# Mixer tail and chunk scan: retention gate product on GpSimd, retention output and first state product issued earlier on TensorE, the LRU 1+tanh term on ScalarE

A Trainium2 kernel in raw Bass, reviewed for correctness before it was run.

## The reference

~~~python
import jax, jax.numpy as jnp
from jax import lax
import numpy as np
D_MODEL = 1024
BATCH = 1
SEQ = 512
DEPTH = 2
DEC_BATCH = 8
DEC_SEQ = 1
PAST_LEN = 4096
PAGE_SIZE = 128
D_MIX = 2 * D_MODEL
CONV_WIDTH = 4
CHUNK = 64
NORM_EPS = 1e-6
SSD_WIDTH = D_MIX // 2
SSD_HEAD_DIM = 64
SSD_HEADS = SSD_WIDTH // SSD_HEAD_DIM
SSD_GROUPS = 2
SSD_HPG = SSD_HEADS // SSD_GROUPS
SSD_STATE = 128
SSD_CONV_DIM = SSD_WIDTH + 2 * SSD_GROUPS * SSD_STATE
RET_WIDTH = D_MIX // 4
RET_HEADS = 4
RET_HEAD_DIM = RET_WIDTH // RET_HEADS
ROPE_BASE = 10000.0
LRU_WIDTH = D_MIX // 4
LRU_BLOCKS = 8
LRU_BLOCK_DIM = LRU_WIDTH // LRU_BLOCKS
LRU_C = 8.0
IN_WIDTH = SSD_WIDTH + SSD_CONV_DIM + SSD_HEADS + 4 * RET_WIDTH + 2 * LRU_WIDTH
PEER_KEYS = 128
PEER_EXPERTS = PEER_KEYS * PEER_KEYS
PEER_HEADS = 8
PEER_TOPK = 16
PEER_QUERY_DIM = 256
PEER_HALF = PEER_QUERY_DIM // 2
PEER_TOKEN_BLOCK = 256
kernel_name = 'hymba_ssd_retnet_rglru_peer_step'
def rmsnorm(x, w=None):
    xf = x.astype(jnp.float32)
    xf = xf * lax.rsqrt(jnp.mean(xf * xf, axis=-1, keepdims=True) + NORM_EPS)
    if w is not None:
        xf = xf * w.astype(jnp.float32)
    return xf
def causal_conv(x, buf, w, b):
    l = x.shape[1]
    xp = jnp.concatenate([buf.astype(x.dtype), x], axis=1)
    y = b.astype(x.dtype)
    for tap in range(CONV_WIDTH):
        y = y + xp[:, tap:tap + l] * w[tap]
    return y, xp[:, l:]
def rotary(x, pos):
    half = x.shape[-1] // 2
    inv = ROPE_BASE ** (-jnp.arange(half, dtype=jnp.float32) / half)
    ang = pos.astype(jnp.float32)[:, None] * inv[None, :]
    cos = jnp.cos(ang)[None, :, None, :]
    sin = jnp.sin(ang)[None, :, None, :]
    x1 = x[..., :half].astype(jnp.float32)
    x2 = x[..., half:].astype(jnp.float32)
    return jnp.concatenate([x1 * cos - x2 * sin, x1 * sin + x2 * cos], axis=-1).astype(x.dtype)
def pad_seq(a, pad):
    return jnp.pad(a, [(0, 0), (0, pad)] + [(0, 0)] * (a.ndim - 2))
def chunked_scan(q, k, v, log_a, s0):
    b, l = q.shape[:2]
    c = min(CHUNK, l)
    nc = -(-l // c)
    pad = nc * c - l
    q, k, v, log_a = (pad_seq(a, pad) for a in (q, k, v, log_a))
    split = lambda a: a.reshape((b, nc, c) + a.shape[2:])
    q, k, v = split(q), split(k), split(v)
    cum = jnp.cumsum(split(log_a.astype(jnp.float32)), axis=2)
    causal = jnp.tril(jnp.ones((c, c), bool))[None, None, :, :, None, None]
    seg = cum[:, :, :, None] - cum[:, :, None, :]
    decay = jnp.exp(jnp.where(causal, seg, -jnp.inf))
    scores = jnp.einsum('bzign,bzjgn->bzijg', q, k)
    y_intra = jnp.einsum('bzijgr,bzjgrp->bzigrp', scores[..., None] * decay, v)
    to_end = jnp.exp(cum[:, :, -1:] - cum)
    chunk_states = jnp.einsum('bzjgn,bzjgrp->bzgrnp', k, v * to_end[..., None])
    chunk_decay = jnp.exp(cum[:, :, -1])
    def carry(s, inp):
        cs, cd = inp
        return s * cd[..., None, None] + cs, s
    s_final, s_in = lax.scan(carry, s0.astype(jnp.float32),
                             (jnp.moveaxis(chunk_states, 1, 0), jnp.moveaxis(chunk_decay, 1, 0)))
    s_in = jnp.moveaxis(s_in, 0, 1)
    y_inter = jnp.einsum('bzign,bzgrnp->bzigrp', q, s_in) * jnp.exp(cum)[..., None]
    y = (y_intra + y_inter).reshape((b, nc * c) + v.shape[3:])[:, :l]
    return y, s_final
def ssd_group(z, xbc, dt, s0, buf, conv_w, conv_b, dt_bias, a_log, d_skip, norm_w):
    b, l, _ = z.shape
    xbc, new_buf = causal_conv(xbc, buf, conv_w, conv_b)
    xbc = jax.nn.silu(xbc)
    xs = xbc[..., :SSD_WIDTH].reshape(b, l, SSD_GROUPS, SSD_HPG, SSD_HEAD_DIM)
    bm = xbc[..., SSD_WIDTH:SSD_WIDTH + SSD_GROUPS * SSD_STATE].reshape(b, l, SSD_GROUPS, SSD_STATE)
    cm = xbc[..., SSD_WIDTH + SSD_GROUPS * SSD_STATE:].reshape(b, l, SSD_GROUPS, SSD_STATE)
    dt = jax.nn.softplus(dt.astype(jnp.float32) + dt_bias.astype(jnp.float32)).reshape(b, l, SSD_GROUPS, SSD_HPG)
    log_a = -dt * jnp.exp(a_log.astype(jnp.float32)).reshape(SSD_GROUPS, SSD_HPG)
    y, s = chunked_scan(cm, bm, xs * dt[..., None], log_a,
                        s0.reshape(b, SSD_GROUPS, SSD_HPG, SSD_STATE, SSD_HEAD_DIM))
    y = y + d_skip.astype(jnp.float32).reshape(SSD_GROUPS, SSD_HPG, 1) * xs
    y = rmsnorm(y.reshape(b, l, SSD_WIDTH) * jax.nn.silu(z.astype(jnp.float32)), norm_w)
    return y, s.reshape(b, SSD_HEADS, SSD_STATE, SSD_HEAD_DIM), new_buf
def retention_group(q, k, v, g, s0, pos):
    b, l, _ = q.shape
    q = rotary(q.reshape(b, l, RET_HEADS, RET_HEAD_DIM), pos)
    k = rotary(k.reshape(b, l, RET_HEADS, RET_HEAD_DIM), pos) * (RET_HEAD_DIM ** -0.5)
    v = v.reshape(b, l, RET_HEADS, 1, RET_HEAD_DIM)
    log_gamma = jnp.log(1.0 - jnp.exp2(-5.0 - jnp.arange(RET_HEADS, dtype=jnp.float32)))
    log_a = jnp.broadcast_to(log_gamma[:, None], (b, l, RET_HEADS, 1))
    y, s = chunked_scan(q, k, v, log_a, s0.reshape(b, RET_HEADS, 1, RET_HEAD_DIM, RET_HEAD_DIM))
    y = rmsnorm(y[:, :, :, 0]).reshape(b, l, RET_WIDTH) * jax.nn.silu(g.astype(jnp.float32))
    return y, s.reshape(b, RET_HEADS, RET_HEAD_DIM, RET_HEAD_DIM)
def lru_combine(left, right):
    a_l, b_l = left
    a_r, b_r = right
    return a_l * a_r, a_r * b_l + b_r
def rglru_group(gate, xr, h0, buf, conv_w, conv_b, wa, ba, wi, bi, lam):
    b, l, _ = xr.shape
    xr, new_buf = causal_conv(xr, buf, conv_w, conv_b)
    xb = xr.reshape(b, l, LRU_BLOCKS, LRU_BLOCK_DIM)
    r = jax.nn.sigmoid(jnp.einsum('blhi,hij->blhj', xb, wa).reshape(b, l, LRU_WIDTH) + ba).astype(jnp.float32)
    i = jax.nn.sigmoid(jnp.einsum('blhi,hij->blhj', xb, wi).reshape(b, l, LRU_WIDTH) + bi).astype(jnp.float32)
    log_a = -LRU_C * r * jax.nn.softplus(-lam.astype(jnp.float32))
    u = jnp.sqrt(-jnp.expm1(2.0 * log_a)) * (i * xr.astype(jnp.float32))
    a_cum, h = lax.associative_scan(lru_combine, (jnp.exp(log_a), u), axis=1)
    h = h + a_cum * h0.astype(jnp.float32)[:, None]
    y = h * jax.nn.gelu(gate.astype(jnp.float32), approximate=False)
    return y, h[:, -1], new_buf
def peer_ffn(x, wq, keys, u_tab, v_tab):
    b, l, d = x.shape
    t = b * l
    tb = min(PEER_TOKEN_BLOCK, t)
    nb = -(-t // tb)
    xt = jnp.pad(x.reshape(t, d), ((0, nb * tb - t), (0, 0))).reshape(nb, tb, d)
    def block(xb):
        q = (xb @ wq).reshape(tb, PEER_HEADS, 2, PEER_HALF)
        s = jnp.einsum('thcn,hckn->thck', q, keys).astype(jnp.float32)
        s_top, i_top = lax.top_k(s, PEER_TOPK)
        cand = s_top[:, :, 0, :, None] + s_top[:, :, 1, None, :]
        cidx = i_top[:, :, 0, :, None] * PEER_KEYS + i_top[:, :, 1, None, :]
        sc, sel = lax.top_k(cand.reshape(tb, PEER_HEADS, PEER_TOPK * PEER_TOPK), PEER_TOPK)
        idx = jnp.take_along_axis(cidx.reshape(tb, PEER_HEADS, PEER_TOPK * PEER_TOPK), sel, axis=-1)
        gate = jax.nn.softmax(sc, axis=-1).reshape(tb, PEER_HEADS * PEER_TOPK)
        idx = idx.reshape(tb, PEER_HEADS * PEER_TOPK)
        act = jax.nn.gelu(jnp.einsum('td,ted->te', xb, u_tab[idx]).astype(jnp.float32), approximate=False)
        return jnp.einsum('te,ted->td', (gate * act).astype(xb.dtype), v_tab[idx])
    y = lax.map(block, xt).reshape(nb * tb, d)[:t]
    return y.reshape(b, l, d)
def layer(x, pos, state, w):
    (n1, w_in, scw, scb, dtb, alog, dsk, snw, lcw, lcb, wa, ba, wi, bi, lam,
     w_out, n2, wq, keys, u_tab, v_tab) = w
    ssd_s, ssd_buf, ret_s, lru_h, lru_buf = state
    h = rmsnorm(x, n1).astype(x.dtype)
    sizes = [SSD_WIDTH, SSD_CONV_DIM, SSD_HEADS, RET_WIDTH, RET_WIDTH, RET_WIDTH, RET_WIDTH, LRU_WIDTH]
    z, xbc, dt, q, k, vr, g, gate, xr = jnp.split(h @ w_in, np.cumsum(sizes).tolist(), axis=-1)
    y_ssd, ssd_s, ssd_buf = ssd_group(z, xbc, dt, ssd_s, ssd_buf, scw, scb, dtb, alog, dsk, snw)
    y_ret, ret_s = retention_group(q, k, vr, g, ret_s, pos)
    y_lru, lru_h, lru_buf = rglru_group(gate, xr, lru_h, lru_buf, lcw, lcb, wa, ba, wi, bi, lam)
    mix = jnp.concatenate([y_ssd, y_ret, y_lru], axis=-1).astype(x.dtype)
    x = x + mix @ w_out
    x = x + peer_ffn(rmsnorm(x, n2).astype(x.dtype), wq, keys, u_tab, v_tab)
    new_state = tuple(s.astype(x.dtype) for s in (ssd_s, ssd_buf, ret_s, lru_h, lru_buf))
    return x, new_state
def setup_inputs(seed: int = 0) -> dict:
    key = jax.random.key(seed)
    ks = iter(jax.random.split(key, 40))
    nrm = lambda shape, scale: jax.random.normal(next(ks), shape, jnp.float32) * scale
    gain = lambda shape: 1.0 + nrm(shape, 0.01)
    dt0 = jnp.exp(jax.random.uniform(next(ks), (DEPTH, SSD_HEADS), jnp.float32, np.log(1e-3), np.log(1e-1)))
    a0 = jax.random.uniform(next(ks), (DEPTH, LRU_WIDTH), jnp.float32, 0.9, 0.999) ** (1.0 / LRU_C)
    return {
        'x_prompt': nrm((BATCH, SEQ, D_MODEL), 1.0),
        'x_sample': nrm((DEC_BATCH, DEC_SEQ, D_MODEL), 1.0),
        'state_ssd': nrm((DEPTH, DEC_BATCH, SSD_HEADS, SSD_STATE, SSD_HEAD_DIM), 0.5),
        'state_ssd_conv': nrm((DEPTH, DEC_BATCH, CONV_WIDTH - 1, SSD_CONV_DIM), 1.0),
        'state_ret': nrm((DEPTH, DEC_BATCH, RET_HEADS, RET_HEAD_DIM, RET_HEAD_DIM), 1.0),
        'state_lru': nrm((DEPTH, DEC_BATCH, LRU_WIDTH), 1.0),
        'state_lru_conv': nrm((DEPTH, DEC_BATCH, CONV_WIDTH - 1, LRU_WIDTH), 1.0),
        'norm1_w': gain((DEPTH, D_MODEL)),
        'w_in': nrm((DEPTH, D_MODEL, IN_WIDTH), D_MODEL ** -0.5),
        'ssd_conv_w': nrm((DEPTH, CONV_WIDTH, SSD_CONV_DIM), CONV_WIDTH ** -0.5),
        'ssd_conv_b': nrm((DEPTH, SSD_CONV_DIM), 0.01),
        'ssd_dt_bias': dt0 + jnp.log(-jnp.expm1(-dt0)),
        'ssd_a_log': jnp.log(jax.random.uniform(next(ks), (DEPTH, SSD_HEADS), jnp.float32, 1.0, 16.0)),
        'ssd_d': gain((DEPTH, SSD_HEADS)),
        'ssd_norm_w': gain((DEPTH, SSD_WIDTH)),
        'lru_conv_w': nrm((DEPTH, CONV_WIDTH, LRU_WIDTH), CONV_WIDTH ** -0.5),
        'lru_conv_b': nrm((DEPTH, LRU_WIDTH), 0.01),
        'lru_wa': nrm((DEPTH, LRU_BLOCKS, LRU_BLOCK_DIM, LRU_BLOCK_DIM), LRU_BLOCK_DIM ** -0.5),
        'lru_ba': nrm((DEPTH, LRU_WIDTH), 0.01),
        'lru_wi': nrm((DEPTH, LRU_BLOCKS, LRU_BLOCK_DIM, LRU_BLOCK_DIM), LRU_BLOCK_DIM ** -0.5),
        'lru_bi': nrm((DEPTH, LRU_WIDTH), 0.01),
        'lru_lambda': jnp.log(a0) - jnp.log1p(-a0),
        'w_out': nrm((DEPTH, D_MIX, D_MODEL), D_MIX ** -0.5),
        'norm2_w': gain((DEPTH, D_MODEL)),
        'peer_wq': nrm((DEPTH, D_MODEL, PEER_HEADS * PEER_QUERY_DIM), D_MODEL ** -0.5),
        'peer_keys': nrm((DEPTH, PEER_HEADS, 2, PEER_KEYS, PEER_HALF), PEER_HALF ** -0.5),
        'peer_u': nrm((DEPTH, PEER_EXPERTS, D_MODEL), D_MODEL ** -0.5),
        'peer_v': nrm((DEPTH, PEER_EXPERTS, D_MODEL), PEER_HEADS ** -0.5),
        'final_norm_w': gain((D_MODEL,)),
    }
def reference(x_prompt, x_sample, state_ssd, state_ssd_conv, state_ret, state_lru, state_lru_conv,
              norm1_w, w_in, ssd_conv_w, ssd_conv_b, ssd_dt_bias, ssd_a_log, ssd_d, ssd_norm_w,
              lru_conv_w, lru_conv_b, lru_wa, lru_ba, lru_wi, lru_bi, lru_lambda, w_out,
              norm2_w, peer_wq, peer_keys, peer_u, peer_v, final_norm_w):
    bp, lp, _ = x_prompt.shape
    act_dtype = x_prompt.dtype
    pos_p = jnp.arange(lp)
    pos_s = PAST_LEN + jnp.arange(x_sample.shape[1])
    zero_state = (jnp.zeros((bp, SSD_HEADS, SSD_STATE, SSD_HEAD_DIM), act_dtype),
                  jnp.zeros((bp, CONV_WIDTH - 1, SSD_CONV_DIM), act_dtype),
                  jnp.zeros((bp, RET_HEADS, RET_HEAD_DIM, RET_HEAD_DIM), act_dtype),
                  jnp.zeros((bp, LRU_WIDTH), act_dtype),
                  jnp.zeros((bp, CONV_WIDTH - 1, LRU_WIDTH), act_dtype))
    hp, hs = x_prompt, x_sample
    new_p, new_s = [], []
    for i in range(DEPTH):
        w = (norm1_w[i], w_in[i], ssd_conv_w[i], ssd_conv_b[i], ssd_dt_bias[i], ssd_a_log[i], ssd_d[i],
             ssd_norm_w[i], lru_conv_w[i], lru_conv_b[i], lru_wa[i], lru_ba[i], lru_wi[i], lru_bi[i],
             lru_lambda[i], w_out[i], norm2_w[i], peer_wq[i], peer_keys[i], peer_u[i], peer_v[i])
        hp, st_p = layer(hp, pos_p, zero_state, w)
        hs, st_s = layer(hs, pos_s, (state_ssd[i], state_ssd_conv[i], state_ret[i], state_lru[i],
                                     state_lru_conv[i]), w)
        new_p.append(st_p)
        new_s.append(st_s)
    y_prompt = rmsnorm(hp, final_norm_w).astype(act_dtype)
    y_sample = rmsnorm(hs, final_norm_w).astype(x_sample.dtype)
    stk = lambda states, j: jnp.stack([s[j] for s in states])
    return (y_prompt, y_sample,
            stk(new_p, 0), stk(new_p, 1), stk(new_p, 2), stk(new_p, 3), stk(new_p, 4),
            stk(new_s, 0), stk(new_s, 1), stk(new_s, 2), stk(new_s, 3), stk(new_s, 4))
_drawn_inputs = setup_inputs
def setup_inputs(seed=0):
    import zlib
    import numpy as np
    out = dict(_drawn_inputs(seed))
    spreads = {}
    factors = {'ssd_d': 3.237, 'lru_ba': 8.0, 'lru_bi': 6.641, 'final_norm_w': 5.481}
    for name, (base, spread) in spreads.items():
        noise = np.random.default_rng([zlib.crc32(name.encode()), seed]).standard_normal(out[name].shape)
        drawn = base * np.exp(spread * noise) if base else spread * noise
        out[name] = __import__('jax').numpy.asarray(drawn.astype(out[name].dtype))
    for name, factor in factors.items():
        out[name] = (out[name] * factor).astype(out[name].dtype)
    return out
~~~

## The kernel before

This version passed the check below.

Parts that the change does not touch are left out, as marked.

~~~python
from contextlib import ExitStack
import numpy as np
import concourse.bass as bass
from concourse import mybir
F32 = mybir.dt.float32
U32 = mybir.dt.uint32
ACT = mybir.ActivationFunctionType
ALU = mybir.AluOpType
AX = mybir.AxisListType
DEPTH, D, SEQ, NS = 2, 1024, 512, 8
T = SEQ + NS
HALF = T // 2
PAST = 4096
EPS = 1e-6
KT = D // 128
H_SSD, P_SSD, N_SSD = 16, 64, 128
H_RET, D_RET = 4, 128
KEYS, H_PEER, TOPK = 128, 8, 16
HC = 2 * H_PEER
SLOTS = H_PEER * TOPK
CH = 128
NCH = SEQ // CH
XBC, XR, KV, Q, Z, G, GATE = 0, 12, 16, 24, 28, 36, 40
NT = 44
Y_SSD, Y_RET, MIX = 16, 24, 28
UNITS = NT + 16 + 16
RING = 4
TILES_L = 1 + NT + 8 + 16
TT = T // 5
NB, BT = 13, T // 13
QUADS = BT // 4
GRP = 4
NG = KEYS // GRP
EARLY = NG // 2
TILE_PAIR = 2 * (BT // 4)
AB = BT
C_N1, C_N2, C_CW, C_CB, C_D, C_NW, C_BA, C_BI, C_LAM, NCOL = 0, 8, 16, 80, 96, 104, 112, 116, 120, 124
K_COS, K_SIN, K_PERM, K_ID, K_MASK, K_DM, K_GAM, K_TE, K_IOTA, K_ONE, K_FW, NCST = np.cumsum(
    [0, T, T, 128, 128, 128, 4 * CH, 4 * CH, 4, 128, 128, 8]).tolist()
CHEAD = 16
GAMMA_CH = [float((1.0 - 2.0 ** (-5 - h)) ** CH) for h in range(H_RET)]
GAMMA = [float(1.0 - 2.0 ** (-5 - h)) for h in range(H_RET)]
SCALE = D_RET ** -0.5
def decoder_step(nc, x, w, wdt, keys, u_tab, v_tab, cols, heads, cbuf, h0, wblk, s_ssd, s_ret, cst, gates, early,
                 y, o_ssd_p, o_ret_p, o_tail, o_cbuf, o_lru, o_ssd_s, o_ret_s):
    with ExitStack() as ctx:
        def sb(name, shape):
            return ctx.enter_context(nc.sbuf_tensor(name, shape, F32))
        def sem(name):
            return ctx.enter_context(nc.semaphore(name))
# ... lines 51 to 53 left out
        C = sb("C", [128, NCST])
        mask = ctx.enter_context(nc.sbuf_tensor("mask", [128, 2, 128], mybir.dt.bfloat16))
# ... lines 56 to 67 left out
        PN = NT * T
        AN = PN + 11360
        AR = sb("AR", [128, AN])
        P = AR[:, 0:PN].rearrange("p (i t) -> p i t", t=T)
# ... lines 72 to 95 left out
        S = take((H_SSD, P_SSD))
# ... lines 97 to 104 left out
        RW = H_SSD * P_SSD + H_SSD + H_RET * D_RET
# ... lines 106 to 112 left out
        R_CUM, R_NCUM, R_DT, R_TE = range(4)
        def row(i):
            return (rows_kept[0:H_SSD, i, :] if i < 4 else rows_tmp[0:H_SSD, i - 4, :])
        top[0] = PN + T
        rr, la, lt = (take((4, T)) for _ in range(3))
        top[0] = 0
        U = [take((8, GRP * 128)) for _ in range(2)]
        gh = take((2, T))
        gijT = take((3, T))
        PEER = top[0]
# ... lines 123 to 142 left out
        V = [take((GRP, D)) for _ in range(2)]
        gt = [take((NB, GRP * BT)) for _ in range(2)]
        W = [take((GRP, T)) for _ in range(2)]
        ga = [take((GRP, T)) for _ in range(2)]
        PS = ctx.enter_context(nc.psum_tensor("PS", [128, 8, 512], F32))
        ident, ones = C[:, K_ID:K_ID + 128], C[:, K_ONE:K_ONE + 128]
        iota = C[:, K_IOTA:K_IOTA + 128]
        def halves(bank):
# ... lines 151 to 158 left out
        w_half = sem("w_half")
        n_sq, n_ss, n_rt, n_h = sem("n_sq"), sem("n_ss"), sem("n_rt"), sem("n_h")
        raw, dt_raw = sem("raw"), sem("dt_raw")
        conv, act_x, mixin = sem("conv"), sem("act_x"), sem("mixin")
        rot_p, rot_x = sem("rot_p"), sem("rot_x")
        dt_q, dt_e, dt_r = sem("dt_q"), sem("dt_e"), sem("dt_r")
        ck_0 = sem("ck_0")
        ck_x, ck_r = sem("ck_x"), sem("ck_r")
        ck_t, ck_tok, ck_atok = sem("ck_t"), sem("ck_tok"), sem("ck_atok")
        ck_s, ck_sc, ck_mr = sem("ck_s"), sem("ck_sc"), sem("ck_mr")
        ck_seg, ck_exp, ck_m = sem("ck_seg"), sem("ck_exp"), sem("ck_m")
        ck_y, ck_yr, ck_ye = sem("ck_y"), sem("ck_yr"), sem("ck_ye")
        ck_st, ck_S, st_p = sem("ck_st"), sem("ck_S"), sem("st_p")
        s_t, s_tk = sem("s_t"), sem("s_tk")
        s_rm, s_bc, s_new = sem("s_rm"), sem("s_bc"), sem("s_new")
        s_y, s_ye = sem("s_y"), sem("s_ye")
        ld_s, st_s = ([sem(f"{n}_s{i}") for i in range(RING)] for n in ("ld", "st"))
        yn_y, yn_sq, yn_ss, yn_rt, yn_m = (sem(f"yn_{n}") for n in ("y", "sq", "ss", "rt", "m"))
        lr_p, lr_a, lr_t = sem("lr_p"), sem("lr_a"), sem("lr_t")
        lr_q, lr_r, lr_h = sem("lr_q"), sem("lr_r"), sem("lr_h")
        states_out, small_out = sem("states_out"), sem("small_out")
        x_mid, st_small = sem("x_mid"), sem("st_small")
        q_in, q_cp, q_s, q_sc = sem("q_in"), sem("q_cp"), sem("q_s"), sem("q_sc")
        q_sm, q_ex, q_g = sem("q_sm"), sem("q_ex"), sem("q_g")
        q_tp, q_tr = sem("q_tp"), sem("q_tr")
        q_free = sem("q_free")
        g_ab, g_mm, g_cp = sem("g_ab"), sem("g_mm"), sem("g_cp")
        g_out = [sem("g_out0"), sem("g_out1")]
        ld_u, ld_v, ld_g = ([sem(f"ld_{n}{i}") for i in range(2)] for n in "uvg")
        m_h, m_gelu, m_w, m_y, m_acc = (sem(f"m_{n}") for n in ("h", "gelu", "w", "y", "acc"))
        a_out, ld_a = [sem("a_out0"), sem("a_out1")], [sem("ld_a0"), sem("ld_a1")]
        st_y = sem("st_y")
        passed = sem("passed")
        v_seq, a_seq = sem("v_seq"), sem("a_seq")
        def apart(eng):
            eng.sem_inc(passed, 1)
        class Order:
# ... lines 196 to 214 left out
        def _(sp):
            sp.dma_start(xT[:, :, :], x).then_inc(ld_x, 16)
            sp.dma_start(C[:, :], cst).then_inc(ld_x, 16)
            for s, n in ((w_free, RING), (pj_free, 2), (m_h, H0), (m_w, W0), (m_y, Y0), (m_gelu, GE0), (m_acc, ACC0),
                         (g_mm, G0), (g_cp, 2)):
                sp.sem_inc(s, n)
            for s in (small_out, states_out, ck_seg, ck_S, ck_ye, ck_st, ck_m, s_new, s_ye, s_bc, act_x, rot_x, q_s, q_sc, q_g, q_tp, q_tr,
                      *st_s, *g_out, *a_out):
                sp.sem_inc(s, 1)
# ... lines 224 to 280 left out
            sp.wait_ge(n_h, KT * (2 * DEPTH + 1))
            sp.dma_start(y, hT[:, :, :]).then_inc(st_y, 16)
            sp.wait_ge(st_y, 16)
        @block.gpsimd
        def _(pool):
            with pool.Fori(0, DEPTH) as l:
# ... lines 287 to 293 left out
                pool.wait_ge(dt_r, l + 1)
                apart(pool)
                with pool.Fori(0, NS // RING) as i:
                    for b in range(RING):
                        pool.wait_ge(st_s[b], 32 * (l * (NS // RING) + i) + 1)
                        apart(pool)
                        pool.dma_start(st_s_t[b], s_ssd[l, i * RING + b]).then_inc(ld_s[b], 16)
                        pool.dma_start(sr_s_t[b], s_ret[l, i * RING + b]).then_inc(ld_s[b], 16)
                pool.wait_ge(ck_0, l + 1)
                apart(pool)
                with pool.Fori(0, NCH) as c:
                    pool.wait_ge(ck_seg, 4 * (l * NCH + c) + 1)
                    rows = hT[0:H_SSD, 0:4, 0:SEQ].rearrange("p i (c j) -> p i c j", j=CH)
                    pool.tensor_copy(crow[0:H_SSD, :, :], rows[:, :, c, :]).then_inc(ck_r, 1)
                pool.wait_ge(ck_S, 7 * NCH * (l + 1) + 1)
                apart(pool)
                pool.dma_start(o_ssd_p[l], S.rearrange("p a b -> p (a b)")).then_inc(st_p, 16)
                pool.dma_start(o_ret_p[l], Sr.rearrange("p a b -> p (a b)")).then_inc(st_p, 16)
                pool.wait_ge(st_p, 32 * l + 32)
                pool.sem_inc(states_out, 1)
                pool.wait_ge(lr_h, 3 * l + 3)
                apart(pool)
                pool.dma_start(o_tail[l], tail[:, :, :]).then_inc(st_small, 16)
                pool.dma_start(o_cbuf[l], cbn[:, :, :, :]).then_inc(st_small, 16)
                pool.dma_start(o_lru[l], lruo[:, :, :]).then_inc(st_small, 16)
                pool.wait_ge(x_mid, KT * l + KT)
                apart(pool)
                pool.dma_start(kT, keys[l]).then_inc(ld_keys, 16)
                pool.wait_ge(st_small, 48 * l + 48)
                pool.sem_inc(small_out, 1)
                pool.wait_ge(q_in, HC * l + HC)
                apart(pool)
                with pool.Fori(1, 5) as t:
                    pool.wait_ge(q_s, l * 5 + t + 1)
                    pool.tensor_copy(qs, qT.rearrange("p h (t c) -> p h t c", c=TT)[:, :, t, :]).then_inc(q_cp, 1)
            pool.wait_ge(st_p, 32 * DEPTH)
            pool.wait_ge(st_small, 48 * DEPTH)
        @block.tensor
        def _(pe):
            mm = pe.matmul
            def sums(src, bank, done, base):
                for k in range(KT):
                    pe.wait_ge(done, base + k + 1)
                    for h in range(2):
                        last = mm(PS[:, bank + h, 0:HALF], ones, src[:, k, hs(h)], start=(k == 0), stop=(k == KT - 1))
                return last
            def unit(l, g, s, b, k0, k1, src, first=True, final=True, normed=None):
                pe.wait_ge(ld_w[s], (l * (UNITS // RING) + g) * 16 + 16)
                for h in range(2):
                    for k in range(8):
                        if normed is not None and h == 0:
                            pe.wait_ge(n_h, normed + k + 1)
                        last = mm(PS[:, 2 * b + h, 0:HALF], ring[:, s, k, :], src[:, k0 + k, hs(h)],
                                  start=(first and k == 0), stop=(final and k == 7), skip_group_check=True)
                return last
            pe.wait_ge(ld_x, 32)
            with pe.Fori(0, DEPTH) as l:
                tile0 = l * TILES_L
                sums(hT, 0, n_sq, 2 * l * KT).then_inc(n_ss, 1)
                pe.wait_ge(ld_small, 96 * l + 96)
                pe.wait_ge(pj_free, tile0 + 1)
                for h in range(2):
                    for k in range(KT):
                        if h == 0:
                            pe.wait_ge(n_h, 2 * l * KT + k + 1)
                        last = mm(PS[0:H_SSD, 6 + h, 0:HALF], wd[:, k, :], hT[:, k, hs(h)], start=(k == 0), stop=(k == KT - 1))
                last.then_inc(pj, 1)
                def project(g, s):
                    pe.wait_ge(pj_free, tile0 + g * RING + s + 2)
                    unit(l, g, s, s % 2, 0, 8, hT).then_inc(pj, 1)
                with pe.Fori(0, 7) as g:
                    for s in range(RING):
                        project(g, s)
                for i in range(4):
                    project(7, i)
                    pe.wait_ge(raw, 28 * l + 28)
                    for j, t0 in enumerate((KV, Q)):
                        pe.wait_ge(rot_x, l * 8 + i * 2 + 1)
                        for h in range(2):
                            last = mm(PS[:, 4 + 2 * j + h, 0:HALF], C[:, K_PERM:K_PERM + 128],
                                      P[:, t0 + i, hs(h)], start=True, stop=True)
                        last.then_inc(rot_p, 1)
                pe.wait_ge(act_x, 16 * l + 16 + 1)
# ... lines 377 to 385 left out
                with pe.Fori(0, NS // RING) as i:
                    for s in range(RING):
# ... lines 388 to 394 left out
                        pe.wait_ge(s_ye, n + 1)
                        mm(PS[:, 7, 0:H_SSD], one, rm_s[0:NS, D:D + H_SSD], start=True, stop=True).then_inc(s_bc, 1)
                        project(i + 8, s)
                        pe.wait_ge(s_new, n + 1 + 1)
# ... lines 399 to 402 left out
                        for h in range(H_RET):
                            last = mm(PS[:, 7, H_SSD + 8 + h:H_SSD + 9 + h], sr_s_t[s][:, h, :], P[:, Q + h, cur],
                                      start=True, stop=True, skip_group_check=True)
                        last.then_inc(s_y, 1)
                for s in range(RING):
# ... lines 408 to 411 left out
                with pe.Fori(0, NCH) as c:
                    it = l * NCH + c
                    pe.wait_ge(ck_x, 2 * it + 2)
                    pe.wait_ge(ck_r, it + 1)
                    pe.wait_ge(ck_ye, 2 * it + 1)
                    for i in range(8):
                        pe.transpose(PS[:, i // 4, (i % 4) * CH:(i % 4 + 1) * CH], xc[:, i, :], ident)
# ... lines 419 to 428 left out
                    for g in range(2):
                        mm(PS[:, 5, g * CH:(g + 1) * CH], xc[:, 8 + g, :], xc[:, 10 + g, :], start=True, stop=True)
                    for h in range(H_RET):
                        last = mm(PS[:, 6, h * CH:(h + 1) * CH], xc[:, 12 + h, :], xc[:, 20 + h, :], start=True, stop=True)
                    last.then_inc(ck_s, 1)
                    def decays(q):
                        if q == 0:
                            pe.wait_ge(ck_tok, 4 * it + 1)
# ... lines 437 to 442 left out
                        seg, cum = 7 - q % 2, 2 + q % 2
                        mm(PS[:, seg, :], mask[:, 0, :], mask[:, 1:2, :].to_broadcast([128, 4, CH]),
                           start=True, stop=False, skip_group_check=True)
                        for r in range(4):
                            h = 4 * q + r
                            pick = C[0:H_SSD, K_ID + h:K_ID + h + 1].to_broadcast([H_SSD, CH])
                            o = slice(r * CH, (r + 1) * CH)
                            mm(PS[:, seg, o], pick, crow[0:H_SSD, 0, :], start=False, stop=(r == 3), skip_group_check=True)
                            last = mm(PS[:, cum, o], pick, crow[0:H_SSD, 0, :], start=True, stop=True)
                        last.then_inc(ck_seg, 1)
                    def outputs(q):
                        pe.wait_ge(ck_m, 12 * it + 3 * q + 3 + 1)
                        if q == 0:
                            pe.wait_ge(ck_tok, 4 * it + 3)
                        for r in range(4):
                            h = 4 * q + r
                            p0 = 64 * (h % 2)
                            o = PS[p0:p0 + 64, h // 8, (h // 2 % 4) * CH:(h // 2 % 4 + 1) * CH]
                            mm(o, vdt[:, h, :], dec[:, q % 2, r, :], start=True, stop=False, skip_group_check=True)
                            last = mm(o, S[:, h, :], ec[:, q % 2, r, :], start=False, stop=True, skip_group_check=True)
                        last.then_inc(ck_y, 1)
                    decays(0)
                    decays(1)
                    outputs(0)
                    decays(2)
                    outputs(1)
                    decays(3)
                    outputs(2)
                    outputs(3)
                    pe.wait_ge(ck_atok, 2 * it + 2)
                    pe.wait_ge(ck_mr, 2 * it + 2)
                    for h in range(H_RET):
                        o = PS[:, 4, h * CH:(h + 1) * CH]
                        mm(o, vtok[:, h, :], mr[:, h, :], start=True, stop=False, skip_group_check=True)
                        last = mm(o, Sr[:, h, :], xc[:, 20 + h, :], start=False, stop=True, skip_group_check=True)
                    last.then_inc(ck_yr, 1)
                    pe.wait_ge(ck_sc, it + 1)
                    pe.wait_ge(ck_exp, 20 * it + 20)
                    for g in range(2):
                        mm(PS[:, (5, 2)[g], :], btok[:, g, :], vend[:, 8 * g:8 * g + 8, :], start=True, stop=True)
                    for h in range(H_RET):
                        last = mm(PS[:, 3, h * CH:(h + 1) * CH], kend[:, h, :], vtok[:, h, :], start=True, stop=True)
                    last.then_inc(ck_st, 1)
                pe.wait_ge(ck_ye, 2 * NCH * (l + 1) + 1)
                for n in range(8):
                    i, j = n // 2, n % 2
                    if n >= 2:
                        pe.wait_ge(lr_a, 8 * l + n - 1)
                    for h in range(2):
                        last = mm(PS[:, 6 * j + h, 0:HALF], blk[:, 4 * j + i, :], P[:, XR + i, hs(h)], start=True, stop=True)
                    last.then_inc(lr_p, 1)
                pe.wait_ge(yn_sq, 9 * l + 1)
                pe.wait_ge(lr_a, 8 * l + 8)
                pe.wait_ge(ck_S, 7 * NCH * (l + 1) + 1)
                for h in range(H_RET):
                    mm(PS[:, h, :], ones, P[:, 8 + h, 0:SEQ], start=True, stop=True)
                for h in range(H_RET):
                    last = mm(PS[:, 6, h * NS:(h + 1) * NS], ones, P[:, 8 + h, SEQ:T], start=True, stop=True)
                last.then_inc(yn_ss, 1)
                sums(P, 4, yn_sq, 9 * l + 1).then_inc(yn_ss, 1)
                with pe.Fori(0, 2) as g:
                    pe.wait_ge(yn_m, 9 * l + 8)
                    for s in range(RING):
                        pe.wait_ge(pj_free, tile0 + NT + g * RING + s)
                        unit(l, NT // RING + 2 * g, s, s, MIX, None, P, final=False).then_inc(w_half, 1)
                    pe.wait_ge(yn_m, 9 * l + 9)
                    pe.wait_ge(lr_h, 3 * l + 3)
                    for s in range(RING):
                        unit(l, NT // RING + 2 * g + 1, s, s, MIX + 8, None, P, first=False).then_inc(pj, 1)
                pe.wait_ge(pj_free, tile0 + NT + 1 + 5 + 2)
                sums(hT, 0, n_sq, (2 * l + 1) * KT).then_inc(n_ss, 1)
                with pe.Fori(0, 4) as g:
                    for s in range(RING):
                        pe.wait_ge(pj_free, tile0 + NT + 9 + g * RING + s + 1)
                        unit(l, NT // RING + 4 + g, s, s % 2, 0, 8, hT, normed=(2 * l + 1) * KT if s == 0 else None).then_inc(pj, 1)
                def scores(n, transposed):
                    pe.wait_ge(q_cp, n + 1)
                    pe.wait_ge(q_sc, n + 1)
                    pe.wait_ge(q_tr, transposed + 1)
                    for j in range(HC):
                        last = mm(PS[0:TT, 4 + j // 4, (j % 4) * KEYS:(j % 4 + 1) * KEYS], qs[:, j, :], kT[:, j, :], start=True, stop=True)
                    last.then_inc(q_s, 1)
                def product(n, b, e):
                    pe.wait_ge(m_gelu, n * GRP + e + GE0 - 1)
                    for h in range(2):
                        for k in range(KT):
                            last = mm(PS[:, 2 * (e % 2) + h, 0:HALF], U[b][:, k, e * 128:(e + 1) * 128],
                                      hT[:, k, hs(h)], start=(k == 0), stop=(k == KT - 1))
                    last.then_inc(m_h, 1)
                def products(n, b, loads):
# ... lines 533 to 581 left out
                LATE = NG - EARLY
# ... lines 583 to 589 left out
                with pe.Fori(0, EARLY // 2 + 1) as i:
                    for b in range(2):
                        results(v0 + LATE - 2 + i * 2 + b, b, ld0 + LATE // 2 + i)
            sums(hT, 0, n_sq, 2 * DEPTH * KT).then_inc(n_ss, 1)
        @block.scalar
        def _(act):
            A = act.activation
            own = Order(act, a_seq)
            def norm(m, ready, base):
                for k in range(KT):
                    act.wait_ge(ready, base + k + 1)
                    A(hT[:, k, :], xT[:, k, :], ACT.Square).then_inc(n_sq, 1)
                act.wait_ge(n_ss, m + 1)
                A(two(rs), halves(0), ACT.Sqrt, bias=eps[:, 0:1], scale=1.0 / D).then_inc(n_rt, 1)
            act.wait_ge(ld_x, 32)
            act.wait_ge(dt_q, 1)
            with act.Fori(0, DEPTH) as l:
# ... lines 607 to 641 left out
                with act.Fori(0, NS // RING) as i:
                    own.restart()
                    for s in range(RING):
                        n = l * NS + i * RING + s
                        take_tile(i + 8, s, ACT.Silu, mixin)
                        act.wait_ge(s_y, n + 1)
                        A(P[:, Y_SSD:Y_SSD + 12, bass.ds(i * RING + s + SEQ, 1)], PS[:, 7, H_SSD:H_SSD + 12].unsqueeze(2), ACT.Copy).then_inc(s_ye, 1)
                        act.dma_start(o_ssd_s[l, i * RING + s], st_s_t[s].rearrange("p a b -> p (a b)")).then_inc(st_s[s], 16)
                        act.dma_start(o_ret_s[l, i * RING + s], sr_s_t[s].rearrange("p a b -> p (a b)")).then_inc(st_s[s], 16)
                group_loop(10, 11, ACT.Gelu, mixin)
                act.wait_ge(act_x, 16 * l + 16 + 1)
                apart(act)
                act.wait_ge(rot_x, 8 * l + 8 + 1)
                apart(act)
                with act.Fori(0, NCH) as c:
                    it = l * NCH + c
                    Pc = P[:, :, 0:SEQ].rearrange("p i (c j) -> p i c j", j=CH)
                    act.wait_ge(ck_m, 12 * it + 1)
# ... lines 660 to 663 left out
                    act.wait_ge(ck_st, it + 1)
                    A(btok.rearrange("p a b -> p (a b)"), PS[:, 2, 0:2 * CH], ACT.Copy).then_inc(ck_atok, 1)
                    A(vtok.rearrange("p a b -> p (a b)"), PS[:, 4, :], ACT.Copy).then_inc(ck_atok, 1)
                    act.wait_ge(ck_s, it + 1)
# ... lines 668 to 670 left out
                    for q in range(4):
# ... lines 672 to 675 left out
                        for r in range(4):
                            h = 4 * q + r
                            A(dec[:, q % 2, r, :], PS[:, 7 - q % 2, r * CH:(r + 1) * CH], ACT.Exp, bias=tok[:, 0, h:h + 1]).then_inc(ck_exp, 1)
                        A(ec[:, q % 2, :, :].rearrange("p a b -> p (a b)"), PS[:, 2 + q % 2, :], ACT.Exp).then_inc(ck_exp, 1)
                    act.wait_ge(ck_y, 4 * it + 4)
                    apart(act)
                    A(Pc[:, Y_SSD:Y_SSD + 8, c, :], PS[:, 0:2, :].rearrange("p b (i j) -> p (b i) j", j=CH), ACT.Copy).then_inc(ck_ye, 1)
                    act.wait_ge(ck_yr, it + 1)
                    apart(act)
                    A(Pc[:, Y_RET:Y_RET + 4, c, :], PS[:, 4, :].rearrange("p (i j) -> p i j", j=CH), ACT.Copy).then_inc(ck_ye, 1)
                for n in range(8):
                    i, j = n // 2, n % 2
                    act.wait_ge(lr_p, 8 * l + n + 1)
                    A(two(hT[:, 4 * j + i, :]), halves(6 * j), ACT.Sigmoid,
                      bias=col[:, (C_BA, C_BI)[j] + i:(C_BA, C_BI)[j] + i + 1]).then_inc(lr_a, 1)
                act.wait_ge(ck_ye, 2 * NCH * (l + 1) + 1)
                act.wait_ge(s_ye, NS * (l + 1) + 1)
                A(P[:, 8:12, :], P[:, Y_RET:Y_RET + 4, :], ACT.Square).then_inc(yn_sq, 1)
                for k in range(8):
                    act.wait_ge(yn_y, 8 * l + k + 1)
                    A(P[:, k, :], P[:, Y_SSD + k, :], ACT.Square).then_inc(yn_sq, 1)
                act.wait_ge(yn_ss, 2 * l + 1)
                A(rr[:, :, 0:SEQ], PS[:, 0:4, :], ACT.Sqrt, bias=eps[:, 0:1], scale=1.0 / D_RET).then_inc(yn_rt, 1)
                A(rr[:, :, SEQ:T], PS[:, 6, 0:4 * NS].rearrange("p (h s) -> p h s", s=NS), ACT.Sqrt,
                  bias=eps[:, 0:1], scale=1.0 / D_RET).then_inc(yn_rt, 1)
                act.wait_ge(yn_ss, 2 * l + 2)
                A(two(rs), halves(4), ACT.Sqrt, bias=eps[:, 0:1], scale=1.0 / D).then_inc(yn_rt, 1)
                act.wait_ge(lr_a, 8 * l + 8)
                for i in range(4):
                    A(la[:, i, :], hT[:, i, :], ACT.Exp, scale=c8[:, 4, i:i + 1]).then_inc(lr_t, 1)
                    A(lt[:, i, :], hT[:, i, :], ACT.Tanh, scale=c8[:, 5, i:i + 1]).then_inc(lr_t, 1)
                act.wait_ge(lr_q, l + 1)
                A(lt, lt, ACT.Sqrt).then_inc(lr_r, 1)
                norm(2 * l + 1, x_mid, KT * l)
                for b in range(RING):
                    act.wait_ge(st_s[b], 32 * (NS // RING) * (l + 1) + 1)
                apart(act)
                with act.Fori(0, 4) as g:
                    own.restart()
                    for s in range(RING):
                        act.wait_ge(pj, tile0 + NT + 9 + g * RING + s + 1)
                        own.then(A(two(qT[:, g * RING + s, :]), halves(2 * (s % 2)), ACT.Copy))
                        act.sem_inc(pj_free, 1)
                        act.sem_inc(w_free, 1)
                        act.sem_inc(q_in, 1)
                def early_gelu(j, e):
                    n = l * NG + j
                    act.wait_ge(m_h, n * GRP + e + 1 + H0)
                    act.wait_ge(a_out[e % 2], 16 * (2 * (l * EARLY + j) + e // 2) + 1)
                    A(two(gh[:, e % 2, :]), halves(2 * (e % 2)), ACT.Gelu).then_inc(m_gelu, 1)
# ... lines 726 to 747 left out
                with act.Fori(0, 4) as t:
                    choice(t, True)
                choice(4, False)
                def gate_quad(n, q, b):
# ... lines 752 to 790 left out
        def _(dve):
            own = Order(dve, v_seq)
            ts, tt, stt = dve.tensor_scalar, dve.tensor_tensor, dve.scalar_tensor_tensor
            def norm(m, w_col):
                dve.wait_ge(n_rt, m + 1)
                own.then(dve.reciprocal(rs, rs))
                for k in range(KT):
                    stt(hT[:, k, :], xT[:, k, :], w_col[:, k:k + 1], rs, ALU.mult, ALU.mult).then_inc(n_h, 1)
            def log1p_of(e, s, w, acc):
                own.then(ts(s, e, 2.0, None, ALU.add))
# ... lines 801 to 811 left out
            with dve.Fori(0, DEPTH) as l:
# ... lines 813 to 870 left out
                with dve.Fori(0, 4) as i:
                    own.restart()
                    for j, t0 in enumerate((KV, Q)):
                        X = P[:, t0 + i, :]
                        dve.wait_ge(rot_p, 8 * l + i * 2 + j + 1)
                        own.mark(tt(two(rt[:, j, :]), halves(4 + 2 * j), two(C[:, K_SIN:K_SIN + T]), ALU.mult))
                        own.then(tt(X, X, C[:, K_COS:K_COS + T], ALU.mult))
                        tt(X, X, rt[:, j, :], ALU.add).then_inc(rot_x, 1)
                own.restart()
                dve.wait_ge(s_t, l + 1)
# ... lines 881 to 885 left out
                with dve.Fori(0, NS // RING) as i:
                    for b in range(RING):
# ... lines 888 to 891 left out
                        dve.wait_ge(s_bc, n + 1)
                        ts(rm_s[0:NS, :], tk_s[0:NS, :], C[0:NS, bass.ds(i * RING + b + K_ID, 1)], None, ALU.mult).then_inc(s_rm, 1)
                        dve.wait_ge(ld_s[b], 32 * (l * (NS // RING) + i + 1))
                        for h in range(H_RET):
# ... lines 896 to 907 left out
                dve.wait_ge(pj, tile0 + 1 + NT)
                own.then(dve.tensor_copy(hT[0:H_SSD, 0:4, 0:SEQ], rows_kept[0:H_SSD, :, 0:SEQ]))
                for b in range(RING):
                    dve.wait_ge(st_s[b], 32 * (NS // RING) * (l + 1) + 1)
# ... lines 912 to 916 left out
                with dve.Fori(0, NCH) as c:
                    own.restart()
                    it = l * NCH + c
                    bc = lambda ap, n: ap.unsqueeze(2).to_broadcast([128, ap.shape[1], n])
                    X = PS[:, 0:2, :].rearrange("p b (h q) -> p (b h) q", q=P_SSD)
# ... lines 922 to 924 left out
                    tt(vdt, X, bc(tok[:, 1, :], P_SSD), ALU.mult).then_inc(ck_tok, 1)
                    tt(vend, X, bc(tok[:, 2, :], P_SSD), ALU.mult).then_inc(ck_tok, 1)
                    tt(kend, PS[:, 3, :].rearrange("p (h j) -> p h j", j=CH), bc(C[:, K_TE:K_TE + 4], CH), ALU.mult).then_inc(ck_tok, 1)
                    dve.wait_ge(ck_s, it + 1)
# ... lines 929 to 943 left out
                    for g in range(2):
                        tt(S[:, 8 * g:8 * g + 8, :], S[:, 8 * g:8 * g + 8, :],
                           PS[:, (5, 2)[g], :].rearrange("p (h q) -> p h q", q=P_SSD), ALU.add).then_inc(ck_S, 1)
                    for h in range(H_RET):
                        stt(Sr[:, h, :], Sr[:, h, :], GAMMA_CH[h], PS[:, 3, h * CH:(h + 1) * CH], ALU.mult, ALU.add).then_inc(ck_S, 1)
                    dve.wait_ge(ck_S, 7 * it + 6 + 1)
                    dve.sem_inc(ck_S, 1)
                own.restart()
                dve.wait_ge(s_ye, NS * (l + 1) + 1)
                dve.wait_ge(ck_ye, 2 * NCH * (l + 1) + 1)
                dve.wait_ge(mixin, 16 * (l + 1))
                for i in range(8):
                    own.mark(stt(P[:, Y_SSD + i, :], P[:, XBC + i, :], col[:, C_D + i:C_D + i + 1], P[:, Y_SSD + i, :], ALU.mult, ALU.add))
                own.settle()
                for i in range(8):
                    tt(P[:, Y_SSD + i, :], P[:, Y_SSD + i, :], P[:, Z + i, :], ALU.mult).then_inc(yn_y, 1)
                dve.wait_ge(lr_a, 8 * l + 8)
                own.mark(tt(hT[:, 4:8, :], hT[:, 4:8, :], P[:, XR:XR + 4, :], ALU.mult))
                dve.wait_ge(yn_rt, 3 * l + 3)
                own.then(dve.reciprocal(rs, rs))
                dve.wait_ge(yn_y, 8 * l + 8)
                for i in range(8):
                    stt(P[:, Z + i, :], P[:, Y_SSD + i, :], col[:, C_NW + i:C_NW + i + 1], rs, ALU.mult, ALU.mult).then_inc(yn_m, 1)
                flat = lambda ap: ap.rearrange("p a b -> p (a b)")
                dve.wait_ge(lr_t, 8 * l + 8)
                own.then(ts(hT[:, 0:4, :], lt, 1.0, None, ALU.add))
                own.then(dve.reciprocal(hT[:, 0:4, :], hT[:, 0:4, :]))
                own.then(stt(flat(lt), flat(lt), 2.0, flat(hT[:, 0:4, :]), ALU.mult, ALU.mult))
                dve.sem_inc(lr_q, 1)
                own.then(dve.reciprocal(rr, rr))
                own.then(tt(P[:, Y_RET:Y_RET + 4, :], P[:, Y_RET:Y_RET + 4, :], rr, ALU.mult))
                tt(P[:, G:G + 4, :], P[:, Y_RET:Y_RET + 4, :], P[:, G:G + 4, :], ALU.mult).then_inc(yn_m, 1)
                dve.wait_ge(lr_r, l + 1)
                own.then(tt(lt, lt, hT[:, 4:8, :], ALU.mult))
                for i in range(4):
                    own.mark(dve.tensor_tensor_scan(hT[:, i, 0:SEQ], la[:, i, 0:SEQ], lt[:, i, 0:SEQ], 0.0, ALU.mult, ALU.add))
                own.then(tt(hT[:, 0:4, SEQ:T], la[:, :, SEQ:T], lru0[:, :, :], ALU.mult))
                own.then(tt(hT[:, 0:4, SEQ:T], hT[:, 0:4, SEQ:T], lt[:, :, SEQ:T], ALU.add))
                dve.tensor_copy(lruo[:, :, :], hT[:, 0:4, SEQ - 1:T]).then_inc(lr_h, 1)
                tt(P[:, GATE:GATE + 4, :], hT[:, 0:4, :], P[:, GATE:GATE + 4, :], ALU.mult).then_inc(lr_h, 1)
                dve.wait_ge(lr_h, 3 * l + 2)
                dve.sem_inc(lr_h, 1)
                own.restart()
                with dve.Fori(0, 2) as g:
                    own.restart()
                    for m in range(RING):
                        dve.wait_ge(pj, tile0 + NT + 1 + g * RING + m + 1)
                        X = two(xT[:, g * RING + m, :])
                        own.then(tt(X, X, halves(2 * m), ALU.add))
                        dve.sem_inc(x_mid, 1)
                        dve.sem_inc(pj_free, 1)
                own.restart()
                norm(2 * l + 1, col[:, C_N2:C_N2 + 8])
                with dve.Fori(0, 5) as t:
                    own.restart()
                    n = l * 5 + t
                    R = slice(0, TT)
# ... lines 1001 to 1020 left out
                    shape = [TT, H_PEER, TOPK, TOPK]
                    own.then(tt(c4, pair[:, :, 0, :].unsqueeze(3).to_broadcast(shape), pair[:, :, 1, :].unsqueeze(2).to_broadcast(shape), ALU.add))
                    top16(cand, H_PEER, c_top, sel)
                    sel1 = sel[R].rearrange("p h k -> p (h k)")
                    own.mark(ts(j_u[R, 0, :], sel1, 4, None, ALU.logical_shift_right))
                    own.mark(ts(j_u[R, 1, :], sel1, 15, None, ALU.bitwise_and))
                    dve.wait_ge(q_tp, n + 1)
                    own.then(tt(gij[R, 0, :].rearrange("p (h k) -> p h k", k=TOPK), c_top[R],
# ... lines 1029 to 1031 left out
                    for side in range(2):
# ... lines 1033 to 1035 left out
                        own.then(tt(oh4, oh4, i_f[R].rearrange("p (h c) j -> p h c j", c=2)[:, :, side, :].unsqueeze(2).to_broadcast(shape), ALU.mult))
                        own.then(dve.tensor_reduce(gij[R, 1 + side, :].unsqueeze(2), oh[R], AX.X, ALU.add))
                    dve.wait_ge(q_ex, n + 1)
                    g3 = gij[R, 0, :].rearrange("p (h k) -> p h k", k=TOPK)
# ... lines 1040 to 1044 left out
                with dve.Fori(0, T // AB) as i:
                    for s in range(AB):
                        if s % 4 == 0:
                            dve.wait_ge(g_mm, (l * (T // AB) + i) * (AB // 4) + s // 4 + 1)
                        t = bass.ds(i * AB + s, 1)
                        ts(Ah[:, s, :], iota, gijT[:, 1, t], gijT[:, 0, t], ALU.is_equal, ALU.mult).then_inc(g_ab, 1)
                        ts(Bh[:, s, :], iota, gijT[:, 2, t], None, ALU.is_equal).then_inc(g_ab, 1)
                def gating(n, b, loads, early_loads=None):
                    dve.wait_ge(ld_g[b], 16 * loads)
# ... lines 1054 to 1062 left out
                def adding(n):
                    for d in range(KT):
                        dve.wait_ge(m_y, n * KT + d + 1 + Y0)
                        X = two(xT[:, d, :])
                        tt(X, X, halves(4 + 2 * (d % 2)), ALU.add).then_inc(m_acc, 1)
                n0, ld0 = l * NG, l * (NG // 2)
                LATE = NG - EARLY
# ... lines 1070 to 1086 left out
def kernel(**inputs):
# ... lines 1088 to 1127 left out
    ang = np.tile((inv[:, None] * pos[None, :]).astype(np.float32), (2, 1)).astype(np.float64)
# ... lines 1129 to 1135 left out
    gam = np.tile(np.concatenate([np.exp((np.arange(CH) + 1) * g) for g in lg])[None], (128, 1))
    te = np.stack([np.exp((CH - 1 - np.arange(CH)) * g) * SCALE for g in lg], axis=1)
    cst = np.concatenate([np.cos(ang), np.sin(ang), perm, np.eye(128), mask, dm, gam, te,
                          np.tile(np.arange(128.0)[None], (128, 1)), np.ones((128, 128))], axis=1).astype(np.float32)
# ... lines 1140 to 1145 left out
    args = {n: nc.dram_tensor(n, a.shape, F32, kind="ExternalInput").ap() for n, a in ins.items()}
    args["gates"] = nc.dram_tensor("gates", (NB, 128, KEYS * BT), F32, kind="Internal").ap()
    args["early"] = nc.dram_tensor("early", (EARLY, 128, GRP * T), F32, kind="Internal").ap()
    args |= {n: nc.dram_tensor(n, s, F32, kind="ExternalOutput").ap() for n, s in outs.items()}
# ... lines 1150 to 1163 left out
~~~

## The change

The change takes work off VectorE and shortens TensorE waits in the mixing stage. GpSimd multiplies the raw retention output by its gate as soon as both exist, so VectorE only applies the reciprocal norm `rr`. In each chunk, the retention output product is issued before the SSD outputs, and the first SSD state product goes before `outputs(3)` to fill the wait for the last decays. ScalarE forms `1 + tanh` with an Identity activation, which leaves VectorE the reciprocal and the final product.

~~~diff
--- before.py
+++ after.py
@@ -173,8 +173,9 @@
         s_rm, s_bc, s_new = sem("s_rm"), sem("s_bc"), sem("s_new")
         s_y, s_ye = sem("s_y"), sem("s_ye")
         ld_s, st_s = ([sem(f"{n}_s{i}") for i in range(RING)] for n in ("ld", "st"))
         yn_y, yn_sq, yn_ss, yn_rt, yn_m = (sem(f"yn_{n}") for n in ("y", "sq", "ss", "rt", "m"))
+        yn_g = sem("yn_g")
         lr_p, lr_a, lr_t = sem("lr_p"), sem("lr_a"), sem("lr_t")
         lr_q, lr_r, lr_h = sem("lr_q"), sem("lr_r"), sem("lr_h")
         states_out, small_out = sem("states_out"), sem("small_out")
         x_mid, st_small = sem("x_mid"), sem("st_small")
@@ -308,8 +309,11 @@
                 pool.wait_ge(ck_S, 7 * NCH * (l + 1) + 1)
                 apart(pool)
                 pool.dma_start(o_ssd_p[l], S.rearrange("p a b -> p (a b)")).then_inc(st_p, 16)
                 pool.dma_start(o_ret_p[l], Sr.rearrange("p a b -> p (a b)")).then_inc(st_p, 16)
+                pool.wait_ge(ck_ye, 2 * NCH * (l + 1) + 1)
+                pool.wait_ge(mixin, 16 * (l + 1))
+                pool.tensor_tensor(P[:, G:G + 4, :], P[:, Y_RET:Y_RET + 4, :], P[:, G:G + 4, :], ALU.mult).then_inc(yn_g, 1)
                 pool.wait_ge(st_p, 32 * l + 32)
                 pool.sem_inc(states_out, 1)
                 pool.wait_ge(lr_h, 3 * l + 3)
                 apart(pool)
@@ -462,25 +466,25 @@
                             last = mm(o, S[:, h, :], ec[:, q % 2, r, :], start=False, stop=True, skip_group_check=True)
                         last.then_inc(ck_y, 1)
                     decays(0)
                     decays(1)
-                    outputs(0)
-                    decays(2)
-                    outputs(1)
-                    decays(3)
-                    outputs(2)
-                    outputs(3)
                     pe.wait_ge(ck_atok, 2 * it + 2)
                     pe.wait_ge(ck_mr, 2 * it + 2)
                     for h in range(H_RET):
                         o = PS[:, 4, h * CH:(h + 1) * CH]
                         mm(o, vtok[:, h, :], mr[:, h, :], start=True, stop=False, skip_group_check=True)
                         last = mm(o, Sr[:, h, :], xc[:, 20 + h, :], start=False, stop=True, skip_group_check=True)
                     last.then_inc(ck_yr, 1)
+                    outputs(0)
+                    decays(2)
+                    outputs(1)
+                    decays(3)
+                    outputs(2)
                     pe.wait_ge(ck_sc, it + 1)
+                    mm(PS[:, 5, :], btok[:, 0, :], vend[:, 0:8, :], start=True, stop=True)
+                    outputs(3)
                     pe.wait_ge(ck_exp, 20 * it + 20)
-                    for g in range(2):
-                        mm(PS[:, (5, 2)[g], :], btok[:, g, :], vend[:, 8 * g:8 * g + 8, :], start=True, stop=True)
+                    mm(PS[:, 2, :], btok[:, 1, :], vend[:, 8:16, :], start=True, stop=True)
                     for h in range(H_RET):
                         last = mm(PS[:, 3, h * CH:(h + 1) * CH], kend[:, h, :], vtok[:, h, :], start=True, stop=True)
                     last.then_inc(ck_st, 1)
                 pe.wait_ge(ck_ye, 2 * NCH * (l + 1) + 1)
@@ -703,8 +707,10 @@
                 act.wait_ge(lr_a, 8 * l + 8)
                 for i in range(4):
                     A(la[:, i, :], hT[:, i, :], ACT.Exp, scale=c8[:, 4, i:i + 1]).then_inc(lr_t, 1)
                     A(lt[:, i, :], hT[:, i, :], ACT.Tanh, scale=c8[:, 5, i:i + 1]).then_inc(lr_t, 1)
+                act.wait_ge(lr_t, 9 * l + 8)
+                A(hT[:, 0:4, :], lt, ACT.Identity, bias=C[:, K_ONE:K_ONE + 1]).then_inc(lr_t, 1)
                 act.wait_ge(lr_q, l + 1)
                 A(lt, lt, ACT.Sqrt).then_inc(lr_r, 1)
                 norm(2 * l + 1, x_mid, KT * l)
                 for b in range(RING):
@@ -964,16 +970,15 @@
                 dve.wait_ge(yn_y, 8 * l + 8)
                 for i in range(8):
                     stt(P[:, Z + i, :], P[:, Y_SSD + i, :], col[:, C_NW + i:C_NW + i + 1], rs, ALU.mult, ALU.mult).then_inc(yn_m, 1)
                 flat = lambda ap: ap.rearrange("p a b -> p (a b)")
-                dve.wait_ge(lr_t, 8 * l + 8)
-                own.then(ts(hT[:, 0:4, :], lt, 1.0, None, ALU.add))
+                dve.wait_ge(lr_t, 9 * l + 9)
                 own.then(dve.reciprocal(hT[:, 0:4, :], hT[:, 0:4, :]))
                 own.then(stt(flat(lt), flat(lt), 2.0, flat(hT[:, 0:4, :]), ALU.mult, ALU.mult))
                 dve.sem_inc(lr_q, 1)
                 own.then(dve.reciprocal(rr, rr))
-                own.then(tt(P[:, Y_RET:Y_RET + 4, :], P[:, Y_RET:Y_RET + 4, :], rr, ALU.mult))
-                tt(P[:, G:G + 4, :], P[:, Y_RET:Y_RET + 4, :], P[:, G:G + 4, :], ALU.mult).then_inc(yn_m, 1)
+                dve.wait_ge(yn_g, l + 1)
+                tt(P[:, G:G + 4, :], P[:, G:G + 4, :], rr, ALU.mult).then_inc(yn_m, 1)
                 dve.wait_ge(lr_r, l + 1)
                 own.then(tt(lt, lt, hT[:, 4:8, :], ALU.mult))
                 for i in range(4):
                     own.mark(dve.tensor_tensor_scan(hT[:, i, 0:SEQ], la[:, i, 0:SEQ], lt[:, i, 0:SEQ], 0.0, ALU.mult, ALU.add))
~~~

## The check

The check is the build for the chip, then a run in the instruction-level simulator with its race detector on. The run must end, and the outputs must be finite and agree with the reference within bounds. The ways it can end:

A. it passes
B. a data race: two accesses to the same memory (SBUF, PSUM or DRAM) that nothing orders, a PSUM bank conflict among them
C. a semaphore race: a wait that different increments can meet, or an increment or clear that is not ordered with a wait and can change what the wait sees
D. deadlock or hang: instructions wait on each other for ever, whether the build finds the cycle, the simulator stops, or the run times out
E. NaN or inf turns up in an output or on the way
F. wrong values: finite, but they differ from the reference by more than the check allows
G. a read of memory that was never written or still holds another tile's data, or an access out of bounds
H. the build refuses the kernel: no space, an operand or instruction that the hardware rules do not allow, or a check of the builder such as low-precision accumulation
I. the chip stops the program with an error

## The review, before the run

**GpSimd product, reads.** It reads `P[:, Y_RET:Y_RET + 4, :]` over all T columns.
- Columns 0..511 come from the chunk copies on ScalarE. `pool.wait_ge(ck_ye, 2 * NCH * (l + 1) + 1)` covers them: one initial increment plus 2×4 per layer gives 9, then 17.
- Columns 512..519 come from the sample copies, which signal `s_ye`. GpSimd does not wait on `s_ye`, although VectorE and ScalarE do. This is the least trusted place.
- An indirect chain should close it. The same sample instruction reads `PS[:, 7, H_SSD:H_SSD + 12]`, and `decays(0)` overwrites all of bank 7. The version that passed must therefore already order TensorE after the last sample copy. From there TensorE raises `ck_y`, ScalarE waits `ck_y` at `4 * it + 4`, and only then raises `ck_ye`. The TensorE wait itself is in omitted lines.

**GpSimd product, writes.** It writes `P[:, G:G + 4, :]`.
- The gate tiles come from ScalarE under `mixin`, at 4+8+4 = 16 per layer. `mixin >= 16 * (l + 1)` matches VectorE's existing wait.
- No visible instruction reads G between that point and the final scaling.
- VectorE waits `yn_g >= l + 1`, with one increment per layer, then scales by `rr`. `own.then(dve.reciprocal(rr, rr))` has already completed.
- `yn_m` stays at 8+1 per layer, so TensorE's waits at `9 * l + 8` and `9 * l + 9` hold.
- Y_RET shares tiles 24..27 with Q. Later writers there follow `yn_g`, `yn_m` and the output projection. ScalarE's Square only reads Y_RET.
- All operands are SBUF fp32 of shape [128, 4, 520], so GpSimd's lack of PSUM access does not matter.
- Delaying `states_out` until `ck_ye` makes no visible cycle, because that layer's remaining ScalarE chunk work does not need it.

**Retention output moved up (bank 4).**
- Bank 4 previously held the V transposes. `ck_atok >= 2 * it + 2` says `vtok` has been copied out.
- `ck_mr >= 2 * it + 2` still precedes the reads of `mr` and `xc[:, 20 + h, :]`.
- A deadlock would need VectorE's second `ck_mr` to sit behind work that depends on `decays(2)`. The bank 6 read must precede `decays(1)`, which overwrites bank 6. The other increment is in omitted lines and most plausibly sits beside it.
- `ck_yr` now rises before `ck_y`. ScalarE still waits for both, and the next chunk waits on `ck_ye` before touching bank 4 again.

**First state product moved up (bank 5).**
- The old occupant is the SSD scores. `pe.wait_ge(ck_sc, it + 1)` still stands directly ahead of the write.
- The dropped `ck_exp` wait protected the cumulative banks 2 and 3. Those products still follow `ck_exp >= 20 * it + 20`.
- `vend` is ready because `outputs(0)` waited `ck_tok >= 4 * it + 3`. `btok` is ready through `ck_atok`.
- `ck_st` is still raised last, so VectorE's additions of the state products to S and Sr cannot overtake the output products.
- The Trainium skill's page "PSUM — Partial Sum Buffer" requires engines to be kept apart by bank and quadrant. Banks 4 and 5 satisfy this with the waits above.
- The relative order of `outputs` and `decays` is unchanged, so the two-deep `dec`/`ec` reuse still works.

**LRU term.**
- `lr_t` now gets 9 increments per layer. ScalarE waits for 8 then 17, and VectorE for 9 then 18.
- ScalarE overwrites `hT[:, 0:4, :]` only after all its Exp and Tanh reads are complete.
- VectorE changes `lt` only after the Identity read has signalled. The later Sqrt still waits on `lr_q`.
- `C[:, K_ONE:K_ONE + 1]` is a [128, 1] fp32 column of ones. The Trainium skill's page "ScalarE: Activation LUTs" gives `func(scale * in + bias)`, so the result is `lt + 1`.

**Numerics and resources.** `(y·g)·rr` differs from `(y·rr)·g` only in rounding. The declarations shown come to about a hundred semaphores, so one more should fit. No new buffer or uninitialised read appears.

Chances: A 0.82, B 0.07, C 0.02, D 0.04, E 0.01, F 0.02, G 0.005, H 0.01, I 0.005.

Forecast: A

## The result

The version passed the check.

## Which parts matter

Each of these was run through the same check:

- the change without its part at lines 312 to 312 (from `pool.wait_ge(st_p, 32 * l + 32)`) of the kernel before: deadlocked ("DeadlockException: Deadlock detected! / simulate(): machine quiescent with 24 timeline(s) still parked — deadlock: /   core 0 I-5244: parked on SemWait { wait: SyncWait { sync_type: semaphore, id: 172, ant_name: Some("x_mid"), wait_mode: sem_ge_reg, wait_value: None, wait_reg: Some("Activation_tmp_5164") }, receive_overhead_ns: 8 }")
- the change without its part at lines 479 to 482 (from `pe.wait_ge(ck_sc, it + 1)`) of the kernel before: deadlocked ("DeadlockException: Deadlock detected! / simulate(): machine quiescent with 30 timeline(s) still parked — deadlock: /   core 0 I-1890: parked on DeviceAcquire { device: Engine { engine: PE, component: WAIT_STAGE }, role: OTHER, parts: DeviceParts { mask: 65535, mode: 0 } }")
- the change without its part at lines 968 to 975 (from `dve.wait_ge(lr_t, 8 * l + 8)`) of the kernel before: failed with a data race ("RaceCondition: Single-core race (core 0) / WRITE(hT) without proper synchronization with prior op WRITE(hT) which is DVE instruction #464, but this WRITE is only synchronized with DVE instructions through #453. / Prior Instruction I-7097 : DVE TensorScalarPtr wait:S[lr_t]>=R[DVE_tmp_7076] out=[dt.float32@hT_set:[[4160, 128], [1, 2080]]] in=[dt.float32@AR_set+27560:[[34240, 128], [1, 2080]], 1] op0=AluOpType.add reverse0=False op1=AluOpType.bypass reverse1=False apply_transpose=False is_tensor_scalar_addr=False is_scalar_tensor_tensor=False is_tensor_tens")

## Why

The change passed. Each moved piece has a producer semaphore in front of its consumer, and the counts were updated on both sides.

**LRU term.** ScalarE now adds a ninth `lr_t` increment per layer.
- `act.wait_ge(lr_t, 9 * l + 8)` is 8, then 17. It holds Identity until the four Exp and four Tanh have finished, because Identity overwrites `hT[:, 0:4, :]`, which they read.
- `dve.wait_ge(lr_t, 9 * l + 9)` is 9, then 18. It holds the in-place reciprocal and the write of `lt` until Identity has finished.

The run with VectorE's old lines restored supports this point. The prior write it reports is the old `ts`, reading `AR_set+27560`. That offset is `lt`: PN 22880 + 520 + `rr` 2080 + `la` 2080. The later WRITE(hT) is not named, but Identity fits. In layer 0 both would have been released by the same eighth increment. Leaving only the number at 8 would let the reciprocal overlap Identity (not run).

**GpSimd product.**
- `pool.wait_ge(ck_ye, 2 * NCH * (l + 1) + 1)` is 9, then 17: one initial increment plus eight per layer. It therefore covers the last retention copy. One less would admit the read before that copy (not run).
- The sample columns have no `s_ye` wait on GpSimd. In ScalarE's code the sample copies stand before the chunk loop whose copies raise `ck_ye`. The race message counts synchronization "through #453", which reads as a prefix of one engine's instructions. On that reading, waiting on a later ScalarE instruction covers the earlier ones.
- `dve.wait_ge(yn_g, l + 1)` orders the in-place product on G before scaling by `rr`.

The run without the GpSimd part deadlocked. In VectorE's code the `yn_g` wait comes after `dve.sem_inc(lr_q, 1)` and before both the ninth `yn_m` increment and the loop that raises `x_mid`. In ScalarE's code `norm(2 * l + 1, x_mid, KT * l)` follows the `lr_q` wait. So ScalarE gets past `lr_q` and parks on `x_mid`, as reported. VectorE waits for a `yn_g` that nobody raises, and TensorE lacks `yn_m >= 9 * l + 9`.

GpSimd's own new waits close no cycle. Its last duty to the chunks, `ck_r`, lies in a loop that has already ended.

**Chunk scan.**
- The bank 4 product still follows `ck_atok` and `ck_mr`.
- The first state product still follows `pe.wait_ge(ck_sc, it + 1)` before writing bank 5.
- Banks 2 and 3 still follow `ck_exp >= 20 * it + 20`.
- `vend` is covered by `ck_tok >= 4 * it + 3` in `outputs(0)`, if the one increment not shown comes first.
- `ck_st` is raised after `outputs(3)`. VectorE's wait for it is in lines left out; if that wait stands before the update of S, VectorE cannot update S under the output products.

The run without the part at 479 to 482 keeps the deletion of the old calls and loses at least `outputs(3)`. In code order, TensorE's `ck_y` increment belongs before its next-chunk wait on `ck_ye`. ScalarE's wait for `ck_y >= 4 * it + 4` stands before the copy that raises `ck_ye`. ScalarE then waits for a missing output, and TensorE waits for ScalarE. If `decays(2)` and `decays(3)` go too, TensorE would already stop at `ck_exp`, provided ScalarE's exponentials wait for `ck_seg` in the lines left out. This shows that the calls must be issued. It does not test the `ck_sc` or `ck_exp` waits.

**Numerics.** `(y·g)·rr` reorders two multiplications, and Identity with a bias of one gives `lt + 1`. Only rounding can change.

**Not settled.** The lines that raise `ck_mr` and `ck_sc` are left out. That the earlier retention product closes no cycle rests on the run having ended. No run isolates one wait. Any gain in speed is not shown.

## On a chip

No run on a chip is shown, and the speed effect of a GpSimd product with two SBUF inputs is open: the Trainium skill's page "SBUF — State Buffer" says a VectorE instruction with two SBUF inputs contends with a GpSimd instruction that reads SBUF. That is contention for a port, not a correctness fault. The PSUM order rests on the semaphores in the code, with only the simulator's pass behind them.

## The review in hindsight

The forecast was right. The deciding steps were the counts: "`lr_t` now gets 9 increments per layer", the single `yn_g` increment per layer, and `ck_ye` at 9 then 17. The run that restored VectorE's old lines confirms that the `lr_t` handover matters.

The place named as least trusted, GpSimd reading sample columns without `s_ye`, was a fair one to examine. The closing argument may have been longer than needed. It went through bank 7 and a TensorE wait in lines left out ("must therefore already order TensorE"). A shorter chain is visible, if ScalarE's instructions finish in order: ScalarE's sample loop precedes its chunk loop, and GpSimd waits on `ck_ye` from the latter.

The review treated `ck_mr` as a question of plausibility. The printed code allows no more, and the pass shows that no deadlock followed.

## What to carry to other kernels

When an extra instruction signals an existing semaphore, recount every wait on it for every loop trip: with the old consumer's lines restored beside the new producer, two writes to one buffer raced. When a product moves to another engine, its increment and the consumer's wait must land together; with the producer absent, the hang surfaced on a third engine's wait (`x_mid`), so trace back from the reported wait. When calls are moved in a pipelined loop, check that each is still issued exactly once, since a run that lost moved calls deadlocked.
